# A change to a kernel

A Trainium2 kernel in Tile. Each change is traced through the code before it is run; then its result is given, and at the end why.

## The inputs

From the reference program:

~~~python
D_MODEL = 1024
BATCH = 1
SEQ = 512
DEPTH = 1
MEM_LEN = 256
HG_HEADS = 4
HG_KEY_DIM = 128
HG_VAL_DIM = 128
HG_KW = HG_HEADS * HG_KEY_DIM
HG_VW = HG_HEADS * HG_VAL_DIM
HG_CHUNK = 64
ATT_Q_HEADS = 8
ATT_KV_HEADS = 2
ATT_GROUP = ATT_Q_HEADS // ATT_KV_HEADS
ATT_HEAD_DIM = 64
ATT_QW = ATT_Q_HEADS * ATT_HEAD_DIM
ATT_KVW = ATT_KV_HEADS * ATT_HEAD_DIM
WINDOW = 128
ATT_BLOCK = 128
ROPE_THETA = 500000.0
ROT_DIM = ATT_HEAD_DIM // 4
MEM_HEADS = 4
MEM_HEAD_DIM = D_MODEL // MEM_HEADS
D_FF = 2816
CONV_WIDTH = 3
NORM_EPS = 1e-6
IN_SPLITS = (HG_KW, HG_KW, HG_KW, HG_VW, HG_VW, ATT_QW, ATT_KVW, ATT_KVW, D_MODEL, D_MODEL)
IN_COLS = sum(IN_SPLITS)
SPLIT_IDX = [int(c) for c in np.cumsum(IN_SPLITS)[:-1]]
DEPTH_2 = 2
N_EVEN = (DEPTH_2 + 1) // 2
N_ODD = DEPTH_2 // 2
POOL_WINDOWS = (2, 4, 8, 16)
POOL_GROUPS = len(POOL_WINDOWS)
POOL_DIM = D_MODEL // 2
POOL_GROUP_DIM = POOL_DIM // POOL_GROUPS
MLA_HEADS = 8
QK_NOPE_DIM = D_MODEL // 16
Q_BLOCK = 128
def setup_inputs(seed=0):
    out = dict(first_inputs(seed))
    for name, value in second_inputs(seed + 1).items():
        if name != "x":
            out[name + "_2"] = value
    return out
def setup_inputs(seed=0):
    import zlib
    import numpy as np
    out = dict(_drawn_inputs(seed))
    spreads = {}
    factors = {'norm_mix': 3.517,
     'hg_norm': 5.359,
     'attn_sink': 64.0,
     'norm_mem': 8.0,
     'norm_mem_kv': 8.0,
     'norm_ffn': 2.682,
     'conv_b': 7.71,
     'a_q_a_norm_2': 8.0,
     'a_kv_a_norm_2': 5.766,
     'a_q_head_norm_2': 8.0,
     'a_k_head_norm_2': 8.0,
     'ffn2_norm_2': 7.688,
     'a_pool_scale_2': 7.448}
    for name, (base, spread) in spreads.items():
        noise = np.random.default_rng([zlib.crc32(name.encode()), seed]).standard_normal(out[name].shape)
        drawn = base * np.exp(spread * noise) if base else spread * noise
        out[name] = __import__('jax').numpy.asarray(drawn.astype(out[name].dtype))
    for name, factor in factors.items():
        out[name] = (out[name] * factor).astype(out[name].dtype)
    return out
~~~

## The kernel

This version passes the check below. Parts that the changes do not touch are left out, as marked.

~~~python
from contextlib import ExitStack
import numpy as np
import concourse.bass as bass
import concourse.tile as tile
from concourse import mybir
from concourse._compat import with_exitstack
F32 = mybir.dt.float32
F32R = mybir.dt.float32r
U8 = mybir.dt.uint8
I32 = mybir.dt.int32
AF = mybir.ActivationFunctionType
ALU = mybir.AluOpType
AX = mybir.AxisListType
S = 512
D = 1024
M = 256
NF = 22
HF = NF // 2
EPS = 1e-6
BIG = 3.0e38
TINY = 2.0 ** -60
LEVELS = (32, 16, 8, 4, 2, 1)
PCOLS = {}
# ... lines 24 to 33 left out
NPAR = _n
CCOLS = {}
# ... lines 36 to 39 left out
NCST = _n
NMSK = 32 * 5
def ts(i, n=128):
    return slice(i * n, (i + 1) * n)
@with_exitstack
def two_blocks(ctx: ExitStack, tc: tile.TileContext, a: dict, out: bass.AP, upto=99):
    nc = tc.nc
    one = ctx.enter_context(tc.tile_pool(name="one", bufs=1))
    wp = ctx.enter_context(tc.tile_pool(name="wp", bufs=3))
    tp = ctx.enter_context(tc.tile_pool(name="tp", bufs=3))
    phase = [one]
    def slot(tag, shape=(128, 512), dt=F32, pool=None):
        return (pool or one).tile(list(shape), dt, tag=tag, name=tag)
    def mslot(i):
        return phase[0].tile([128, 520], F32, tag=f"s{i}", name=f"s{i}")
    def tmp(n=512, dt=F32):
        return tp.tile([128, 520], dt, tag="tmp", name="tmp")[:, :n]
    def ctmp(n=512):
        return phase[0].tile([128, 512], F32, tag="ctmp", name="ctmp", bufs=3)[:, :n]
    pcount = [0]
    banks = [None, 0]
    def set_banks(**bufs):
        if banks[0] is not None:
            banks[0].__exit__(None, None, None)
        banks[0] = tc.tile_pool(name="pp", bufs=1, space=bass.MemoryType.PSUM, reuse_waits="tile")
        banks[1] = banks[0].__enter__()
        banks.append(bufs)
    ctx.callback(lambda: banks[0].__exit__(None, None, None))
    def bank(tag):
        bufs = banks[-1]
        tag = tag if tag in bufs else "pc" if "pc" in bufs else "pg"
        return banks[1].tile([128, 512], F32, tag=tag, name=tag, bufs=bufs[tag])
    def psum():
        return bank("pg")
    def cpsum():
        return bank("pc")
    def npsum():
        return bank("pn")
    def opsum():
        return bank("po")
    par = one.tile([128, NPAR], F32, name="par")
    cst = one.tile([128, NCST], F32, name="cst")
    msk = one.tile([128, NMSK], U8, name="msk")
    nc.sync.dma_start(par, a["par"])
    x = [one.tile([128, 512], F32, name=f"x{c}") for c in range(8)]
    def P(name, i, n=1):
        o = PCOLS[name] + i
        return par[:, o:o + n]
    def C(name, n, i=0):
        o = CCOLS[name] + i
        return cst[:, o:o + n]
    ident = C("ident", 128)
    ones = C("ones", 128)
    extra = [None, 0]
    def weights(src, n, view=None):
# ... lines 95 to 99 left out
        wr = pool.tile([128, 1024], F32, tag="wr" + sfx, name="wr", bufs=bufs + (sfx == ""))
        wh = pool.tile([128, 1024], F32R, tag="wh" + sfx, name="wh", bufs=bufs)
        wl = pool.tile([128, 1024], F32R, tag="wl" + sfx, name="wl", bufs=bufs)
        nc.sync.dma_start(wr[:, :n] if view is None else view(wr[:, :n]), src)
        nc.scalar.copy(wh[:, :n], wr[:, :n])
        nc.vector.tensor_tensor(wl[:, :n], wr[:, :n], wh[:, :n].bitcast(F32), ALU.subtract)
        return wh, wl
    def mm3(ps, lh, ll, rh, rl, first, last):
        nc.tensor.matmul(ps, lh, rh, start=first, stop=False)
        nc.tensor.matmul(ps, lh, rl, start=False, stop=False)
        nc.tensor.matmul(ps, ll, rh, start=False, stop=last)
    def split(src, ht, lt):
        nc.scalar.copy(ht, src)
        nc.vector.tensor_tensor(lt, src, ht.bitcast(F32), ALU.subtract)
    def split_g(src, g, ht, lt):
        nc.scalar.activation(ht, src, AF.Copy, scale=g)
        nc.vector.scalar_tensor_tensor(lt, src, g, ht.bitcast(F32), ALU.mult, ALU.subtract)
    def unit(w, n, kc, cols=128):
        return weights(w[n], kc * cols, lambda t: t.rearrange("p (k m) -> p k m", k=kc))
    def project(w, n, kc, ah, al, ps=None, cols=128, w0=None):
        wh, wl = unit(w, n, kc, cols) if w0 is None else w0
        ps = psum() if ps is None else ps
        for k in range(kc):
            mm3(ps, wh[:, ts(k, cols)], wl[:, ts(k, cols)], ah[k], al[k], k == 0, k == kc - 1)
        return ps
    def project2(w, n, kc, ah, al):
        wh, wl = weights(w[n:n + 2].rearrange("n p k m -> p n k m"), 2 * kc * 128,
                         lambda t: t.rearrange("p (n k m) -> p n k m", n=2, k=kc))
        res = []
        for j in range(2):
            ps = psum()
            for k in range(kc):
                o = ts(j * kc + k)
                mm3(ps, wh[:, o], wl[:, o], ah[k], al[k], k == 0, k == kc - 1)
            res.append(ps)
        return res
    class Acc:
        def __init__(self, tag):
            self.t = (phase[0] if tag == "acc2" else one).tile([128, 512], F32, tag=tag, name=tag, bufs=1)
            self.n = 0
        def add(self, src, scale=1.0, last=False, n=512, eng=None):
            if self.n == 0:
                nc.scalar.activation(self.t[:, :n], src, AF.Square, scale=scale)
            else:
                q = tmp(n)
                nc.scalar.activation(q, src, AF.Square, scale=scale)
                (nc.vector if last else eng or nc.gpsimd).tensor_tensor(self.t[:, :n], self.t[:, :n], q, ALU.add)
            self.n += 1
    def keep(n=4):
        keep.i = (keep.i + 1) % 8
        return one.tile([128, 8], F32, tag=f"kp{keep.i}", name="kp")[:, :n]
    keep.i = 0
    def small(n=8):
        return tp.tile([128, 16], F32, tag="sm", name="sm", bufs=12)[:, :n]
    mhalf = one.tile([128, 8], F32, name="mhalf")
    nc.vector.memset(mhalf, -0.5)
    def colsum(src, nt=4, rows=128, ps=None, o=0):
        r = rows if isinstance(rows, slice) else slice(0, rows)
        ps = npsum() if ps is None else ps
        for i in range(nt):
            nc.tensor.matmul(ps[:, o + i:o + i + 1], src[r, ts(i)], ones[r, 0:1], start=True, stop=True)
        return ps
    def rsqrt(ms, n):
        r = keep(n)
        nc.gpsimd.tensor_tensor(r, ms, mhalf[:, :n], ALU.pow)
        return r
    def rstd(src, width, nt=4, rows=128):
        ps = colsum(src, nt, rows)
        ms = small(nt)
        nc.vector.tensor_scalar(ms, ps[:, :nt], 1.0 / width, EPS, ALU.mult, ALU.add)
        return rsqrt(ms, nt)
    def spread_ps(col, nt=4):
        ps = npsum()
        for i in range(nt):
            nc.tensor.matmul(ps[:, ts(i)], col[:, i:i + 1].to_broadcast([128, 128]), ident, start=True, stop=True)
        return ps
    def spread(col, nt=4, tag="rb"):
        ps = spread_ps(col, nt)
        pool, bufs = (one, 2) if tag == "rb" else (phase[0], 1)
        rb = pool.tile([128, 512], F32, tag=tag, name=tag, bufs=bufs)[:, :nt * 128]
        nc.scalar.copy(rb, ps[:, :nt * 128])
        return rb
    xh = [None] * 8
    xl = [None] * 8
    def xtiles(c):
        xh[c] = slot(f"xh{c}", dt=F32R)
        xl[c] = slot(f"xl{c}", dt=F32R)
    class Prep:
        def __init__(self, gain, i0=0):
            self.gain, self.i0 = gain, i0
            self.acc = Acc("acc")
        def operand(self, c):
            xtiles(c)
            split_g(x[c], P(self.gain, self.i0 + c), xh[c], xl[c])
        def __call__(self, c):
            self.operand(c)
            self.acc.add(x[c], last=c == 7)
        def finish_col(self):
            self.col = rstd(self.acc.t, D)
        def finish_row(self):
            self.rb = spread(self.col)
    def hslot(i):
        return slot(f"hh{i}", dt=F32R), slot(f"hl{i}", dt=F32R)
    def residual(ps, c, rb=None, f=1.0):
        if rb is None:
            nc.vector.tensor_tensor(x[c], x[c], ps, ALU.add)
        else:
            t = tmp()
            nc.vector.scalar_tensor_tensor(t, ps, f, rb, ALU.mult, ALU.mult)
            nc.vector.tensor_tensor(x[c], x[c], t, ALU.add)
    def ffn(prep, gate, up, goff, uoff, wd, factor, nxt, conv=False):
        for half in range(2):
            hh, hl = [], []
            for j in range(HF):
                n = half * HF + j
                pg = project(gate, goff + n, 8, xh, xl)
                if n == 0:
                    prep.finish_col()
                pu = project(up, uoff + n, 8, xh, xl)
                if n == 0:
                    prep.finish_row()
                rb = prep.rb
                if conv:
                    g = tmp(514)
                    nc.gpsimd.memset(g[:, 0:1], 0.0)
                    nc.gpsimd.memset(g[:, 513:514], 0.0)
                    nc.vector.tensor_tensor(g[:, 1:513], pg, rb, ALU.mult)
                    y = ctmp()
                    nc.scalar.activation(y, g[:, 0:512], AF.Identity, scale=P("conv_w", n), bias=P("conv_b", n))
                    for k in (1, 2):
                        nc.vector.scalar_tensor_tensor(
                            y, g[:, k:k + 512], P("conv_w", 22 * k + n), y, ALU.mult, ALU.add)
                else:
                    y = ctmp()
                    nc.vector.tensor_tensor(y, pg, rb, ALU.mult)
                nc.scalar.activation(y, y, AF.Silu)
                nc.vector.tensor_tensor(y, y, pu, ALU.mult)
                h, l = hslot((half * HF + j) % 12)
                split(y, h, l)
                hh.append(h)
                hl.append(l)
            for c in range(8):
                ps = psum()
                for k0, k1 in ((0, 6), (6, HF)):
                    kk = half * HF
                    wh, wl = weights(wd[c][:, kk + k0:kk + k1], (k1 - k0) * 128,
                                     lambda t: t.rearrange("p (k m) -> p k m", m=128))
                    for k in range(k0, k1):
                        mm3(ps, wh[:, ts(k - k0)], wl[:, ts(k - k0)], hh[k], hl[k], k == 0, k == HF - 1)
                residual(ps, c, prep.rb, factor)
                if half == 1:
                    nxt(c)
    def dump():
        for c in range(8):
            nc.sync.dma_start(out[ts(c)], x[c])
    def steps(gen, n):
        for _ in range(n):
            if next(gen, gen) is gen:
                return
    mixers = tc.tile_pool(name="mix", bufs=1)
    phase[0] = mixers.__enter__()
    set_banks(pg=3, pc=4, po=1)
    QR, FZF, FZB, GR, QA, KA, VA, GTR, GTA = 0, 4, 8, 12, 16, 20, 21, 22, 30
    win = a["w_in"]
    nc.sync.dma_start(x[0], a["x"][ts(0)])
    w_ka = unit(win, KA, 8)
    for c in range(1, 4):
        nc.sync.dma_start(x[c], a["x"][ts(c)])
    w_va = unit(win, VA, 8)
    for c in range(4, 8):
        nc.sync.dma_start(x[c], a["x"][ts(c)])
    nc.sync.dma_start(cst, a["cst"])
    posi = slot("hh0", dt=I32)
    nc.sync.dma_start(posi, bass.AP(a["positions"].tensor, 0, [[0, 128], [1, 512]]))
    nc.scalar.copy(small(8), mhalf)
    prep = Prep("norm_mix")
    for c in range(8):
        prep.operand(c)
    for c in range(8):
        prep.acc.add(x[c], eng=nc.vector)
    ps_ka = project(win, KA, 8, xh, xl, w0=w_ka)
    prep.finish_col()
    ps_va = project(win, VA, 8, xh, xl, w0=w_va)
    prep.finish_row()
    rb, rcol = prep.rb, prep.col
    cos, sin = slot("hl6"), slot("hl7")
    ang, kq, ta = ctmp(), ctmp(), ctmp()
    nc.vector.tensor_copy(ang, posi)
    nc.vector.tensor_scalar(ang, ang, C("invf", 1), None, ALU.mult)
    nc.vector.tensor_scalar(kq, ang, float(1.0 / (2 * np.pi)), 12582912.0, ALU.mult, ALU.add)
    nc.vector.tensor_scalar(kq, kq, -12582912.0, None, ALU.add)
    c1, c2 = 6.28125, 0.0019340515136718750
    for cc in (c1, c2, float(2 * np.pi - c1 - c2)):
        nc.vector.scalar_tensor_tensor(ang, kq, -cc, ang, ALU.mult, ALU.add)
    pi32 = float(np.float32(3.1415925))
    nc.vector.tensor_scalar(ang, ang, pi32, -pi32, ALU.min, ALU.max)
    nc.scalar.activation(ta, ang, AF.Abs)
    nc.vector.tensor_scalar(ta, ta, -1.0, float(np.pi / 2), ALU.mult, ALU.add)
    nc.scalar.activation(sin, ang, AF.Sin)
    nc.scalar.activation(cos, ta, AF.Sin)
    nc.vector.tensor_scalar(sin, sin, C("sgn", 1), None, ALU.mult)
    lbt = one.tile([128, 32], F32, name="lbt")
    lb, fa, fb = lbt[:, 0:8], lbt[:, 8:16], lbt[:, 16:24]
    for d in range(2):
        l0, l1 = P("lower_bounds", 8 * d, 4), P("lower_bounds", 8 * d + 4, 4)
        mx, e0, e1 = small(4), small(4), small(4)
        nc.vector.tensor_tensor(mx, l0, l1, ALU.max)
        nc.vector.tensor_tensor(e0, l0, mx, ALU.subtract)
        nc.vector.tensor_tensor(e1, l1, mx, ALU.subtract)
        nc.scalar.activation(e0, e0, AF.Exp)
        nc.scalar.activation(e1, e1, AF.Exp)
        nc.vector.tensor_tensor(e1, e1, e0, ALU.add)
        nc.vector.reciprocal(e1, e1)
        nc.vector.tensor_tensor(lb[:, ts(d, 4)], e0, e1, ALU.mult)
    nc.vector.tensor_scalar(fa, lb, -0.5, 0.5, ALU.mult, ALU.add)
    nc.vector.tensor_tensor(fb, lb, fa, ALU.add)
    tinyc = one.tile([128, 1], F32, name="tinyc")
    nc.vector.memset(tinyc, TINY)
    nsink = one.tile([128, 8], F32, name="nsink")
    nc.vector.tensor_scalar(nsink, P("attn_sink", 0, 8), -1.0, None, ALU.mult)
    scan = phase[0].tile([128, 520], F32, name="scan")
    nc.gpsimd.memset(scan, 1.0)
    nc.gpsimd.memset(scan.rearrange("p (c i) -> p c i", i=65)[:, :, 0:1], 0.0)
    SWAP = [(i + 8) % 16 if i < 16 else i for i in range(32)]
    def rotated(ps, dst):
        t, u = tmp(), tmp()
        nc.vector.tensor_tensor(t, ps, rb, ALU.mult)
        nc.vector.stream_shuffle(u, t, SWAP)
        nc.gpsimd.tensor_tensor(t, t, cos, ALU.mult)
        nc.vector.tensor_tensor(u, u, sin, ALU.mult)
        nc.vector.tensor_tensor(dst, t, u, ALU.add)
    va = slot("hl5")
    ka = slot("hl4", dt=F32R)
    kt = ctmp()
    rotated(ps_ka, kt)
    nc.scalar.copy(ka, kt)
    vt = tmp()
    nc.vector.tensor_tensor(vt, ps_va, rb, ALU.mult)
    ps = opsum()
    for i in range(4):
        nc.tensor.transpose(ps[:, ts(i)], vt[:, ts(i)], ident)
    nc.scalar.copy(va, ps)
    qa = []
    for c in range(4):
        t, h, l = tmp(), slot(f"hl{c}", dt=F32R), slot(f"hh{8 + c}", dt=F32R)
        rotated(project(win, QA + c, 8, xh, xl), t)
        split(t, h, l)
        qa.append((h, l))
    kal = slot("hl6", dt=F32R)
    nc.vector.tensor_tensor(kal, kt, ka.bitcast(F32), ALU.subtract)
    mskf = ctmp(NMSK)
    nc.sync.dma_start(mskf, a["msk"])
    nc.vector.tensor_copy(msk, mskf)
    def gla_proj(h):
        b = h % 2
        q = mslot(b)[:, :512]
        t, u = tmp(), tmp()
        nc.vector.tensor_tensor(t, project(win, QR + h, 8, xh, xl), rb, ALU.mult)
        nc.scalar.activation(u, t, AF.Tanh, scale=0.5)
        nc.vector.scalar_tensor_tensor(q, u, 1.0, t, ALU.add, ALU.mult)
        nc.vector.tensor_scalar(q, q, float(0.5 * 128 ** -0.5), None, ALU.mult)
        res = [q]
        yield
        for d, z in ((0, FZF), (1, FZB)):
            t = tmp()
            nc.vector.tensor_tensor(t, project(win, z + h, 8, xh, xl), rb, ALU.mult)
            nc.scalar.activation(t, t, AF.Tanh, scale=0.5)
            i = 4 * d + h
            nc.vector.tensor_scalar(t, t, fa[:, i:i + 1], fb[:, i:i + 1], ALU.mult, ALU.add)
            k = mslot(2 + 2 * d + b)[:, :512]
            nc.vector.tensor_scalar(k, t, -1.0, 1.0, ALU.mult, ALU.add)
            cc = mslot(6 + 2 * d + b)
            cv = cc.rearrange("p (c i) -> p c i", i=65)
            nc.gpsimd.memset(cv[:, :, 0:1], 0.0)
            nc.scalar.activation(cv[:, :, 1:65], t.rearrange("p (c i) -> p c i", i=64), AF.Ln, bias=tinyc)
            nc.vector.tensor_tensor_scan(cc, scan, cc, 0.0, ALU.mult, ALU.add)
            res += [k, cv]
            if d == 1:
                heads[h] = res
            yield
    heads = {}
    def gx(dt=F32):
        return phase[0].tile([128, 512], dt, tag="gx", name="gx", bufs=4)
    def gla_core(h):
        q, kf, cf, kb, cb = heads[h]
        incf, incb = cf[:, :, 1:65], cb[:, :, 0:64]
        s4 = phase[0].tile([128, 2560], F32, tag="big", name="big")
        sd = s4.rearrange("p (a b) -> p a b", b=640)[:, :, 0:128]
        sb = phase[0].tile([128, 128], F32, tag="sb", name="sb", bufs=2)
        sb3 = sb.rearrange("p (a b) -> p a b", b=32)
        def blocks(lt, rt):
            ps = cpsum()
            for i in range(4):
                for j in range(4):
                    o = ts(4 * i + j, 32)
                    nc.tensor.matmul(ps[ts(j, 32), ts(i, 32)], lt[:, o], rt[:, o], start=True, stop=True)
            return ps[:, 0:128]
        ks = ctmp()
        nc.gpsimd.tensor_tensor(ks, kf, kb, ALU.add)
        nc.scalar.copy(sb, blocks(q, ks))
        yield
        for li, m in enumerate(LEVELS):
            nb = 32 // m
            sh = [128, 8, nb, m]
            ka_, qa_ = gx(), gx()
            half = lambda t, s: t.rearrange("p (c b t j) -> p c b t j", c=8, t=2, j=m)[:, :, :, s, :]
            flat = lambda t, s: t.rearrange("p (b t j) -> p b t j", t=2, j=m)[:, :, s, :]
            inner = lambda t, s: t.rearrange("p c (b t j) -> p c b t j", t=2, j=m)[:, :, :, s, :]
            bdf, bdb = [c[:, :, 0:64].rearrange("p c (b j) -> p c b j", j=2 * m)[:, :, :, m:m + 1].to_broadcast(sh)
                        for c in (cf, cb)]
            nc.gpsimd.tensor_tensor(half(ka_, 0), bdf, inner(incf, 0), ALU.subtract)
            nc.gpsimd.tensor_tensor(half(qa_, 1), inner(incf, 1), bdf, ALU.subtract)
            nc.gpsimd.tensor_tensor(half(ka_, 1), inner(incb, 1), bdb, ALU.subtract)
            nc.gpsimd.tensor_tensor(half(qa_, 0), bdb, inner(incb, 0), ALU.subtract)
            nc.scalar.activation(ka_, ka_, AF.Exp)
            nc.scalar.activation(qa_, qa_, AF.Exp)
# ... lines 416 to 418 left out
            if m == 32:
                ps = cpsum()
                for i in range(4):
                    for g in range(4):
                        r, cl = ts(4 * i + g, 32), ts(4 * i + (g ^ 1), 32)
                        nc.tensor.matmul(ps[ts(g, 32), ts(i, 32)], ka_[:, r], qa_[:, cl], start=True, stop=True)
                for g in range(4):
                    nc.scalar.copy(sd[ts(g, 32), :, ts(g ^ 1, 32)],
                                   ps[ts(g, 32), 0:128].rearrange("p (a b) -> p a b", b=32))
            else:
                mk = msk[:, ts(li - 1, 32)].unsqueeze(1).to_broadcast([128, 4, 32])
                nc.vector.copy_predicated(sb3, mk, blocks(ka_, qa_).rearrange("p (a b) -> p a b", b=32))
            yield
        v3 = lambda t: t.rearrange("p (c i) -> p c i", i=64)
        side = []
        exs = []
        for d, k, cv, inc in ((0, kf, cf, incf), (1, kb, cb, incb)):
            ex = phase[0].tile([128, 16], F32, tag="ex", name="ex", bufs=2)
            nc.gpsimd.memset(ex, 0.0)
            t1 = cv[:, :, 64]
            nc.vector.tensor_copy(ex[:, 0:8:4], t1[:, 1:8:4])
# ... lines 440 to 448 left out
            nc.scalar.activation(v3(ea), inc, AF.Exp)
            nc.gpsimd.tensor_tensor(v3(eb), cv[:, :, 64:65].to_broadcast([128, 8, 64]), inc, ALU.subtract)
            nc.scalar.activation(eb, eb, AF.Exp)
            qc, kc = (ea, eb) if d == 0 else (eb, ea)
            nc.vector.tensor_tensor(qc, qc, q, ALU.mult)
            nc.vector.tensor_tensor(kc, kc, k, ALU.mult)
            side.append((kc, qc))
            exs.append(ex)
            yield
        ps = cpsum()
        for i in range(4):
            for d in range(2):
                kc, qc = side[d]
                r, cl = (0, 64) if d == 0 else (64, 0)
                nc.tensor.matmul(ps[r:r + 64, ts(i, 64)], kc[:, i * 128 + r:i * 128 + r + 64],
                                 qc[:, i * 128 + cl:i * 128 + cl + 64], start=True, stop=True)
        for r, cl in ((0, 64), (64, 0)):
            nc.scalar.copy(sd[r:r + 64, :, cl:cl + 64], ps[r:r + 64, 0:256].rearrange("p (a b) -> p a b", b=64))
        yield
        for w, eo in ((128, 0), (256, 8)):
            nb = 512 // (2 * w)
            nbank = 1 if w == 128 else 2
            v4 = lambda t: t.rearrange("p (b t c i) -> p b t c i", b=nb, t=2, i=64)
            pss = [None, None]
            if w == 128:
                pss = [cpsum()] * 2
            for d in range(2):
                kc, qc = side[d]
                first, second = (kc, qc) if d == 0 else (qc, kc)
                xx = ctmp()
                ev = exs[d][:, eo:eo + 8].rearrange("p (b t c) -> p b t c", b=nb, t=2).unsqueeze(4)
                for s, srcs in ((0, first), (1, second)):
# ... lines 481 to 484 left out
                if w == 128:
                    for bb in range(2):
                        ko, qo = (2 * bb, 2 * bb + 1) if d == 0 else (2 * bb + 1, 2 * bb)
                        nc.tensor.matmul(pss[0][:, ts(2 * bb + d)], xx[:, ts(ko)], xx[:, ts(qo)],
                                         start=True, stop=True)
                else:
                    ps = cpsum()
                    ko, qo = (0, 1) if d == 0 else (1, 0)
                    for r in range(2):
                        nc.tensor.matmul(ps[:, ts(r, 256)], xx[:, ts(2 * ko + r)], xx[:, ts(qo, 256)],
                                         start=True, stop=True)
                    o = 2 * ko * 512 + qo * 256
                    nc.scalar.copy(bass.AP(s4.tensor, s4.offset + o, [s4.ap[0], [512, 2], [1, 256]]),
                                   ps.rearrange("p (a b) -> p a b", b=256))
            if w == 128:
                nc.scalar.copy(bass.AP(s4.tensor, s4.offset + 128, [s4.ap[0], [1280, 2], [384, 2], [1, 128]]),
                               pss[0].rearrange("p (a d b) -> p a d b", a=2, d=2))
            yield
        for j in range(4):
            nc.scalar.copy(sd[ts(j, 32), :, ts(j, 32)], sb[ts(j, 32)].rearrange("p (a b) -> p a b", b=32))
        po = cpsum()
        for i in range(4):
            nc.tensor.matmul(po, vr[i][:, ts(h)], s4[:, ts(i, 512)], start=i == 0, stop=i == 3)
        sq = ctmp()
        nc.scalar.activation(sq, po, AF.Square)
        nc.vector.scalar_tensor_tensor(gs[h], po, P("hg_norm", h), gs[h], ALU.mult, ALU.mult)
        rc = rstd(sq, 128)
        yield
        pr = spread_ps(rc)
        nc.vector.scalar_tensor_tensor(gs[h], gs[h], 0.5, pr, ALU.mult, ALU.mult)
        yield
    def softmax_tail(p, offs, den, extra=None):
        rd = small(4)
        if extra is not None:
            nc.vector.tensor_tensor(den, den, extra, ALU.add)
        nc.vector.reciprocal(rd, den)
        for i in range(4):
            o0, o1 = offs[i], offs[i + 1]
            nc.vector.tensor_scalar(p[:, o0:o1], p[:, o0:o1], rd[:, i:i + 1], None, ALU.mult)
    def ptile():
        return phase[0].tile([128, 1280], F32, tag="p", name="p", bufs=2)
    def hcols(n=4):
        return [phase[0].tile([128, 4], F32, tag="hc", name="hc", bufs=8) for _ in range(n)]
    woffs = (0, 256, 640, 1024, 1280)
    def window():
        for c in range(4):
            pts = []
            for half in range(2):
                hd = c + 4 * half
                rows = ts(half, 64)
                p = ptile()
                nm, mx, den, es = hcols(4)
                for i in range(4):
                    lo, hi = max(0, i - 1), min(4, i + 2)
                    n = (hi - lo) * 128
                    sc = cpsum()
                    o = slice(lo * 128, hi * 128)
                    mm3(sc[:, :n], *[t[rows, ts(i)] for t in qa[c]], ka[rows, o], kal[rows, o], True, True)
                    if i in (1, 2):
                        sv = sc[:, :512].rearrange("p (a b) -> p a b", b=256)[:, :, 0:128]
                        mv = C("wm", 256).rearrange("p (a b) -> p a b", b=128)
                    else:
                        sv = sc[:, 128:256] if i == 0 else sc[:, 0:128]
                        mv = C("wm", 128, 128) if i == 0 else C("wm", 128)
                    nc.vector.tensor_tensor(sv, sv, mv, ALU.min)
                    nc.vector.tensor_reduce(mx[:, i:i + 1], sc[:, :n], AX.X, ALU.max)
                    nc.vector.tensor_scalar(nm[:, i:i + 1], mx[:, i:i + 1], -0.125, nsink[:, hd:hd + 1],
                                            ALU.mult, ALU.min)
                    nc.scalar.activation(p[:, woffs[i]:woffs[i] + n], sc[:, :n], AF.Exp, bias=nm[:, i:i + 1],
                                         scale=0.125, accum_out=den[:, i:i + 1])
                    yield
                nc.scalar.activation(es, nm, AF.Exp, bias=P("attn_sink", hd))
                softmax_tail(p, woffs, den, es)
                pts.append(p)
            po = opsum()
            for i in range(4):
                lo, hi = max(0, i - 1), min(4, i + 2)
                n = (hi - lo) * 128
                pbs = []
                for p in pts:
                    pt = cpsum()
                    for j in range(hi - lo):
                        nc.tensor.transpose(pt[:, ts(j)], p[:, woffs[i] + j * 128:woffs[i] + j * 128 + 128], ident)
                    pb = ctmp()
                    nc.scalar.copy(pb[:, :n], pt[:, :n])
                    pbs.append(pb)
                yield
                for j in range(hi - lo):
                    for half in range(2):
                        o = (lo + j) * 128 + 64 * half
                        nc.tensor.matmul(po[ts(half, 64), ts(i)], va[:, o:o + 64], pbs[half][:, ts(j)],
                                         start=j == 0, stop=j == hi - lo - 1)
            t = slot(f"hh{8 + c}")
            nc.scalar.copy(t, po)
            oa.append(t)
            yield
    oa, sgr, sga, gs = [], [], [], []
    def gate(c, base, dst, tag):
        t = slot(tag)
        nc.vector.tensor_tensor(t, project(win, base + c, 8, xh, xl), rb, ALU.mult)
        nc.scalar.activation(t, t, AF.Tanh, scale=0.5)
        dst.append(t)
    def swish2(c):
        t, u = slot(f"hl{8 + c}"), tmp()
        nc.vector.tensor_tensor(t, project(win, GR + c, 8, xh, xl), rb, ALU.mult)
        nc.scalar.activation(u, t, AF.Tanh, scale=0.5)
        nc.vector.scalar_tensor_tensor(t, u, 1.0, t, ALU.add, ALU.mult)
        gs.append(t)
    wgen = window()
    vps = [psum(), psum(), psum(), opsum()]
    for k2 in range(4):
        wh, wl = weights(a["w_in_v"][0][:, 2 * k2:2 * k2 + 2], 1024, lambda t: t.rearrange("p (k m) -> p k m", m=512))
        for kk in range(2):
            k = 2 * k2 + kk
            for i in range(4):
                nc.tensor.matmul(vps[i], xh[k][:, ts(i)], wh[:, ts(kk, 512)], start=k == 0, stop=False)
                nc.tensor.matmul(vps[i], xl[k][:, ts(i)], wh[:, ts(kk, 512)], start=False, stop=False)
                nc.tensor.matmul(vps[i], xh[k][:, ts(i)], wl[:, ts(kk, 512)], start=False, stop=k == 7)
    vr = []
    for i in range(4):
        v = mslot(10 + i)[:, :512]
        nc.scalar.activation(v, vps[i], AF.Copy, scale=rcol[:, i:i + 1])
        vr.append(v)
    pg = gla_proj(0)
    for _ in range(3):
        steps(pg, 1)
        steps(wgen, 4)
    def fillers():
        for h in range(4):
            swish2(h)
            yield
            if h < 3:
                g = gla_proj(h + 1)
                for _ in range(3):
                    steps(g, 1)
                    yield
            if h < 2:
                for c in range(4):
                    gate(4 * h + c, GTR, sgr, f"hh{4 * h + c}")
                    yield
        for c in range(8):
            gate(c, GTA, sga, f"hl{c}")
            yield
    def cores():
        for h in range(4):
            yield from gla_core(h)
    fill, core = fillers(), cores()
    next(fill)
    for n in range(40):
        steps(core, 2)
        if n < 19:
            steps(wgen, 4)
        if n == 19:
            steps(wgen, 99)
        steps(fill, 1)
    yh, yl = [], []
    for c, t in enumerate(oa):
        h, l = slot(f"xh{c}", dt=F32R), slot(f"xl{c}", dt=F32R)
        split(t, h, l)
        yh.append(h)
        yl.append(l)
    for c in range(0, 8, 2):
        for j, ps in enumerate(project2(a["w_br_att"], c, 4, yh[:4], yl[:4])):
            nc.vector.scalar_tensor_tensor(sga[c + j], sga[c + j], 1.0, ps, ALU.add, ALU.mult)
    for c, t in enumerate(gs):
        h, l = slot(f"xh{4 + c}", dt=F32R), slot(f"xl{4 + c}", dt=F32R)
        split(t, h, l)
        yh.append(h)
        yl.append(l)
    kmh, kml = [], []
    macc = Acc("acc2")
    for c2 in range(4):
        t = mslot(c2)[:, :512]
        nc.sync.dma_start(t.rearrange("p (k m) -> p k m", k=2),
                          a["mem"][c2 * 256:(c2 + 1) * 256].rearrange("(k p) m -> p k m", p=128))
        h, l = hslot(8 + c2)
        for j in range(2):
            c = 2 * c2 + j
            o = ts(j, 256)
            split_g(t[:, o], P("norm_mem_kv", c), h[:, o], l[:, o])
            macc.add(t[:, o], n=256, last=c == 7)
            kmh.append(h[:, o])
            kml.append(l[:, o])
    mh, ml = [], []
    for c in range(0, 8, 2):
        for j, ps in enumerate(project2(a["w_br_rec"], c, 4, yh[4:], yl[4:])):
            t = sgr[c + j]
            nc.vector.scalar_tensor_tensor(t, t, 1.0, ps, ALU.add, ALU.mult)
            nc.gpsimd.tensor_tensor(t, t, sga[c + j], ALU.add)
            u = tmp()
            nc.scalar.activation(u, t, AF.Copy, scale=0.5)
            h, l = hslot(c + j)
            split(u, h, l)
            mh.append(h)
            ml.append(l)
    prep = Prep("norm_mem")
    for c in range(8):
        if c == 0:
            kcol = rstd(macc.t, D, nt=2)
        if c == 2:
            krb = spread(kcol, nt=2, tag="rb2")
        residual(project(a["w_mix_out"], c, 8, mh, ml), c)
        prep(c)
    if upto == 1:
        dump()
        mixers.__exit__(None, None, None)
        return
    def rslot(i):
        return phase[0].tile([128, 520], F32R, tag=f"s{i}", name=f"s{i}")[:, :512]
    km = []
    for c in range(8):
        if c % 2 == 0:
            kh, kl = rslot(4 + c // 2), slot(f"hl{c}", dt=F32R)
        ps = psum()
        project(a["w_mem_k"], c, 8, kmh, kml, ps=ps[:, :256])
        t, o = tmp(256), ts(c % 2, 256)
        nc.vector.tensor_tensor(t, ps[:, :256], krb, ALU.mult)
        split(t, kh[:, o], kl[:, o])
        km.append((kh[:, o], kl[:, o]))
    vm = [[None, None], [None, None]]
    vml = phase[0].tile([128, 2560], F32R, tag="big", name="big")
    def mem_values(nn):
        vps = [psum() for _ in range(2)]
        for k2 in range(4):
            wh, wl = weights(a["w_mem_v"][nn][:, 2 * k2:2 * k2 + 2], 1024,
                             lambda t: t.rearrange("p (k m) -> p k m", m=512))
            for kk in range(2):
                k = 2 * k2 + kk
                for i in range(2):
                    nc.tensor.matmul(vps[i], kmh[k][:, ts(i)], wh[:, ts(kk, 512)], start=k == 0, stop=False)
                    nc.tensor.matmul(vps[i], kml[k][:, ts(i)], wh[:, ts(kk, 512)], start=False, stop=False)
                    nc.tensor.matmul(vps[i], kmh[k][:, ts(i)], wl[:, ts(kk, 512)], start=False, stop=k == 7)
            if k2 < 3:
                yield
        for i in range(2):
            vh, vl = rslot(8 + 2 * nn + i), vml[:, ts(2 * nn + i, 512)]
            split_g(vps[i], kcol[:, i:i + 1], vh, vl)
            vm[nn][i] = (vh, vl)
        yield
    moffs = (0, 256, 512, 768, 1024)
    oh, ol, qm = [], [], []
    def mem_q(c):
        t, h, l = tmp(), rslot(c % 4), slot(f"hh{c}", dt=F32R)
        nc.vector.tensor_tensor(t, project(a["w_mem_q"], c, 8, xh, xl), prep.rb, ALU.mult)
        split(t, h, l)
        qm.append((h, l))
    def mem_head(hd):
        p = ptile()
        nm, den = hcols(2)
        for i in range(4):
            sc = cpsum()
            for j in range(2):
                h, l = qm[2 * hd + j]
                mm3(sc[:, :256], h[:, ts(i)], l[:, ts(i)], *km[2 * hd + j], j == 0, j == 1)
            nc.vector.tensor_reduce(nm[:, i:i + 1], sc[:, :256], AX.X, ALU.max)
            nc.vector.tensor_scalar(nm[:, i:i + 1], nm[:, i:i + 1], -0.0625, None, ALU.mult)
            nc.scalar.activation(p[:, ts(i, 256)], sc[:, :256], AF.Exp, bias=nm[:, i:i + 1], scale=0.0625,
                                 accum_out=den[:, i:i + 1])
            if i % 2:
                yield
        softmax_tail(p, moffs, den)
        yield
        pts = []
        for mt in range(2):
            pt = cpsum()
            for i in range(4):
                nc.tensor.transpose(pt[:, ts(i)], p[:, i * 256 + mt * 128:i * 256 + mt * 128 + 128], ident)
            pb = gx(F32R), gx(F32R)
            split(pt, *pb)
            pts.append(pb)
            yield
        for j in range(2):
            col = hd * 256 + j * 128
            po = cpsum()
            for mt in range(2):
                mm3(po, *[v[:, ts(col % 512 // 128)] for v in vm[col // 512][mt]], *pts[mt], mt == 0, mt == 1)
            h, l = hslot(2 * hd + j)
            split(po, h, l)
            oh.append(h)
            ol.append(l)
            yield
    prep.finish_col()
    steps(mem_values(0), 99)
    prep.finish_row()
    mem_q(0)
    mem_q(1)
    def fillers():
        for c in range(2, 5):
            mem_q(c)
            yield
        g = mem_values(1)
        for _ in range(2):
            steps(g, 2)
            yield
        for c in range(5, 8):
            mem_q(c)
            yield
    fill = fillers()
    for hd in range(4):
        g = mem_head(hd)
        while True:
            if next(g, g) is g:
                break
            if next(g, g) is g:
                break
            steps(fill, 1)
    prep = Prep("norm_ffn")
    for c in range(8):
        residual(project(a["w_mem_o"], c, 8, oh, ol), c)
        prep(c)
    if upto == 2:
# ... lines 796 to 799 left out
    class Prep2(Prep):
        def __init__(self):
            self.acc = Acc("acc")
            self.acc2 = Acc("acc2")
            self.gg = one.tile([128, 8], F32, name="gg")
            nc.vector.tensor_tensor(self.gg, P("final_norm", 0, 8), P("ffn1_norm_2", 0, 8), ALU.mult)
        def __call__(self, c):
            xtiles(c)
            split_g(x[c], self.gg[:, c:c + 1], xh[c], xl[c])
            self.acc.add(x[c], last=c == 7)
            self.acc2.add(x[c], scale=P("final_norm", c), last=c == 7)
        def finish_col(self):
            self.r1 = r1 = rstd(self.acc.t, D)
            ps = colsum(self.acc2.t)
            ms = small(4)
            nc.vector.tensor_tensor(ms, r1, r1, ALU.mult)
            nc.vector.tensor_tensor(ms, ms, ps[:, :4], ALU.mult)
            nc.vector.tensor_scalar(ms, ms, 1.0 / D, EPS, ALU.mult, ALU.add)
            self.col = keep(4)
            nc.vector.tensor_tensor(self.col, r1, rsqrt(ms, 4), ALU.mult)
        def finish_row(self):
            self.rb = spread(self.col)
            rb1 = spread(self.r1, tag="rb2")
            for c in range(8):
                nc.vector.scalar_tensor_tensor(x[c], x[c], P("final_norm", c), rb1, ALU.mult, ALU.mult)
    def network():
        pool = tc.tile_pool(name="net", bufs=1, reuse_waits="tile")
        phase[0] = extra[0] = pool.__enter__()
        set_banks(pg=7, pn=1)
        return pool
    def network_end(pool):
        pool.__exit__(None, None, None)
        extra[0] = None
# ... lines 833 to 849 left out
    mixers = tc.tile_pool(name="mix2", bufs=1, reuse_waits="tile")
    phase[0] = mixers.__enter__()
    set_banks(pg=2, pc=4, pn=1, po=1)
    zw = a["a_w_in_2"]
    tq, tk, tk2 = mslot(0)[:, :512], mslot(1)[:, :512], mslot(2)[:, :512]
    nc.sync.dma_start(tq, a["rot_q"])
    nc.sync.dma_start(tk[64:128], a["rot_k"][:, 0:512])
    nc.sync.dma_start(tk2[64:128], a["rot_k"][:, 512:1024])
    def latent(n0, nch, gname, tags, accname):
        hs, ls = [], []
        acc = Acc(accname)
        for c in range(nch):
            ps = project(zw, n0 + c, 8, xh, xl)
            h = slot(tags[2 * c], dt=F32R, pool=None if tags[2 * c][0] == "h" else phase[0])
            l = slot(tags[2 * c + 1], dt=F32R, pool=None if tags[2 * c][0] == "h" else phase[0])
            split_g(ps, P(gname, c), h, l)
            acc.add(ps, last=True)
            hs.append(h)
            ls.append(l)
        return hs, ls, acc
    def lat_col(acc, width):
        ps = colsum(acc.t)
        ms = small(4)
        nc.vector.tensor_tensor(ms, r1sq, ps[:, :4], ALU.mult)
        nc.vector.tensor_scalar(ms, ms, 1.0 / width, EPS, ALU.mult, ALU.add)
        c = keep(4)
        nc.vector.tensor_tensor(c, r1, rsqrt(ms, 4), ALU.mult)
        return c
# ... lines 878 to 884 left out
    kvcol = lat_col(kvacc, 256)
    kps = project(a["a_w_rope_2"], 0, 8, xh, xl)
    kvb = spread(kvcol, tag="rb2")
    kr0, ksq, kr = mslot(3)[:, :512], mslot(4)[:, :512], mslot(5)[:, :512]
    up = slice(64, 128)
    nc.vector.tensor_tensor(kr0[up], kps[up], prep.rb[up], ALU.mult)
# ... lines 891 to 901 left out
    wh, wl = weights(a["a_w_kv_v_2"][0], 1024, lambda t: t.rearrange("p (k m) -> p k m", m=512))
    vv = []
    for i in range(4):
        ps = psum()
        for k in range(2):
            mm3(ps, kvh[k][:, ts(i)], kvl[k][:, ts(i)], wh[:, ts(k, 512)], wl[:, ts(k, 512)], k == 0, k == 1)
        v = mslot(6 + i)[:, :512]
        nc.scalar.activation(v, ps, AF.Copy, scale=kvcol[:, i:i + 1])
        vv.append(v)
# ... lines 911 to 935 left out
    qt, kt, qs, sqs = {}, {}, {}, {}
    def q_proj(hd):
        ps = psum()
        project(a["a_w_q_up_2"], hd, 3, qh_, ql_, ps=ps)
        sq = gx()
        nc.scalar.activation(sq[0:96], ps[0:96], AF.Square)
        t = mslot((1, 2, 3)[hd % 3])[:, :512]
        nc.vector.scalar_tensor_tensor(t, ps, P("qh", 0), tq, ALU.mult, ALU.mult)
        qt[hd], sqs[hd] = t, [sq]
    def k_proj(pr):
        ps = project(a["a_w_kv_k_2"], pr, 2, kvh, kvl)
        for half in range(2):
            hd = 2 * pr + half
            t = mslot((11, 12, 13, 14)[hd % 4])[:, :512]
            nc.vector.tensor_tensor(t[0:64], ps[ts(half, 64)], kvb[ts(half, 64)], ALU.mult)
            sq = gx()
            nc.scalar.activation(sq[0:64], t[0:64], AF.Square)
            kt[hd] = t
            sqs[hd, 1] = sq
    def norm_col(hd):
        pc = colsum(sqs[hd][0], rows=96)
        colsum(sqs[hd, 1], rows=64, ps=pc, o=4)
        ms = small(8)
        nc.vector.tensor_tensor(ms[:, 0:4], qcol2, pc[:, 0:4], ALU.mult)
        nc.vector.tensor_tensor(ms[:, 4:8], pc[:, 4:8], krs, ALU.add)
        nc.vector.tensor_scalar(ms, ms, 1.0 / 96, EPS, ALU.mult, ALU.add)
        rr = phase[0].tile([128, 8], F32, tag="rr", name="rr", bufs=4)
        nc.gpsimd.tensor_tensor(rr, ms, mhalf[:, :8], ALU.pow)
        qs[hd] = rr
    def norm_row(hd):
        rr = qs[hd]
        c = phase[0].tile([128, 4], F32, tag="qs", name="qs", bufs=4)
        nc.vector.tensor_tensor(c, rr[:, 0:4], qcol, ALU.mult)
        nc.vector.tensor_scalar(c, c, float(96 ** -0.5), None, ALU.mult)
        qs[hd] = c
        pk = spread_ps(rr[:, 4:8])
        t = kt[hd]
        nc.vector.scalar_tensor_tensor(t[0:64], t[0:64], P("kh", 0)[0:64], pk[0:64], ALU.mult, ALU.mult)
        nc.vector.tensor_tensor(t[up], kr[up], pk[up], ALU.mult)
    ath, atl = [None] * 8, [None] * 8
    soft = {}
    def score(hd, i):
        if hd not in soft:
            soft[hd] = (phase[0].tile([128, 1280], F32, tag="p", name="p", bufs=3), *hcols(2))
        p, nm, den = soft[hd]
        n = (i + 1) * 128
        sc = cpsum()
        nc.tensor.matmul(sc[:, :n], qt[hd][:, ts(i)], kt[hd][:, :n], start=True, stop=True)
        nc.vector.tensor_tensor(sc[:, ts(i)], sc[:, ts(i)], C("wm", 128, 128), ALU.min)
        nc.vector.tensor_reduce(nm[:, i:i + 1], sc[:, :n], AX.X, ALU.max)
        nc.vector.tensor_scalar(nm[:, i:i + 1], nm[:, i:i + 1], qs[hd][:, i:i + 1], -1.0, ALU.mult, ALU.mult)
        nc.scalar.activation(p[:, coffs[i]:coffs[i] + n], sc[:, :n], AF.Exp, bias=nm[:, i:i + 1],
                             scale=qs[hd][:, i:i + 1], accum_out=den[:, i:i + 1])
# ... lines 989 to 992 left out
        po, pbs = pos[pr], []
        for half in range(2):
# ... lines 995 to 1001 left out
        for half in range(2):
# ... lines 1003 to 1008 left out
    def pool_out(g):
        wph, wpl = weights(a["a_w_pool_2"][:, g], 128)
        ps = psum()
        mm3(ps, wph[:, :128], wpl[:, :128], *pool_in[g], True, True)
        ath[g], atl[g] = hslot(g)
        split_g(ps, P("a_pool_scale_2", g), ath[g], atl[g])
# ... lines 1015 to 1094 left out
        pb = project(cw, c, 8, xh, xl)
# ... lines 1096 to 1105 left out
    def last(c):
        nc.sync.dma_start(out[ts(c)], x[c])
    ffn(prep, a["ffn2_w_gate_2"], a["ffn2_w_up_2"], NF, NF, a["ffn2_w_down_2"][1], 0.5, last)
    network_end(net)
def _fm(w):
    k, n = w.shape
    return np.ascontiguousarray(w.reshape(k // 128, 128, n // 128, 128).transpose(2, 1, 0, 3))
def _mv(w):
    k, n = w.shape
    return np.ascontiguousarray(w.reshape(k // 128, 128, n // 512, 512).transpose(2, 1, 0, 3))
# ... lines 1116 to 1118 left out
    def put(name, v):
        v = np.asarray(v, f)
        cst[:, CCOLS[name]:CCOLS[name] + v.shape[1]] = v
# ... lines 1122 to 1151 left out
    def put(name, v):
        v = v.reshape(-1, 128).T
        par[:, PCOLS[name]:PCOLS[name] + v.shape[1]] = v
# ... lines 1155 to 1196 left out
def kernel(**inputs):
    import concourse.bacc as bacc
    from concourse.bass_utils import run_bass_kernel_spmd
    arrays = _layout(inputs)
    nc = bacc.Bacc("TRN2", target_bir_lowering=False, num_devices=1, dynamic_dma_scratch_size=1024)
    aps = {k: nc.dram_tensor(f"in_{k}", v.shape, mybir.dt.from_np(v.dtype), kind="ExternalInput").ap()
           for k, v in arrays.items()}
    out = nc.dram_tensor("out_x", (D, S), F32, kind="ExternalOutput").ap()
    with tile.TileContext(nc) as tc:
        two_blocks(tc, aps, out)
    res = run_bass_kernel_spmd(nc, [{f"in_{k}": v for k, v in arrays.items()}], core_ids=[0])
    return np.ascontiguousarray(res.results[0]["out_x"].T)[None]
~~~

## The check

Each version is built for the chip and then run in the instruction-level simulator with its race detector on. The run must end, and the outputs must be finite and agree with the reference within bounds. A version can fail by a data race, a semaphore race, a deadlock, NaN or inf, wrong values, a read of memory that it has not written, or a refusal by the build. The simulator fills memory that was never written with NaN and refuses most reads of bytes that still belong to an earlier tile. Tile gives a tile its slot at its first write; tiles of one tag take their slots in the order in which the code first writes them, while other ready work may be reordered; a deadlock over slots is found when the kernel is built. The race detector takes semaphore waits and drains, with what follows from them, as order. Queue order serves between TensorE's matmuls and transposes, except in the row-tile case below; on another engine it does not order a compute instruction's write after an earlier compute instruction's read, whatever the distance. It also counts as data races, when nothing orders them, two engines on one PSUM bank and 32-partition quadrant, reads included; two matmuls from different row tiles of one tiling mode into one bank and quadrant; and two Pool instructions in which different Q7 cores both read or both write the same 16 partitions, the cores being counted from each operand's start partition. A wait on an engine's compute instruction covers its earlier compute instructions. Most reads of SBUF or PSUM bytes last written under another tensor's name are refused, padding included.

## Change 1, to the kernel above

~~~diff
--- before.py
+++ after.py
@@ -330,9 +330,8 @@
         nc.vector.tensor_tensor(dst, t, u, ALU.add)
     va = slot("hl5")
     ka = slot("hl4", dt=F32R)
-    kt = ctmp()
+    kt = mslot(0)[:, :512]
     rotated(ps_ka, kt)
-    nc.scalar.copy(ka, kt)
     vt = tmp()
     nc.vector.tensor_tensor(vt, ps_va, rb, ALU.mult)
     ps = opsum()
@@ -341,12 +340,9 @@
     nc.scalar.copy(va, ps)
     qa = []
     for c in range(4):
-        t, h, l = tmp(), slot(f"hl{c}", dt=F32R), slot(f"hh{8 + c}", dt=F32R)
-        rotated(project(win, QA + c, 8, xh, xl), t)
-        split(t, h, l)
+        h, l = slot(f"hl{c}", dt=F32R), slot(f"hh{8 + c}", dt=F32R)
+        rotated(project(win, QA + c, 8, xh, xl), l.bitcast(F32))
         qa.append((h, l))
-    kal = slot("hl6", dt=F32R)
-    nc.vector.tensor_tensor(kal, kt, ka.bitcast(F32), ALU.subtract)
     mskf = ctmp(NMSK)
     nc.sync.dma_start(mskf, a["msk"])
     nc.vector.tensor_copy(msk, mskf)
@@ -605,6 +601,10 @@
         v = mslot(10 + i)[:, :512]
         nc.scalar.activation(v, vps[i], AF.Copy, scale=rcol[:, i:i + 1])
         vr.append(v)
+    kal = slot("hl6", dt=F32R)
+    split(kt, ka, kal)
+    for h, l in qa:
+        split(l.bitcast(F32), h, l)
     pg = gla_proj(0)
     for _ in range(3):
         steps(pg, 1)
@@ -670,11 +670,9 @@
         for j, ps in enumerate(project2(a["w_br_rec"], c, 4, yh[4:], yl[4:])):
             t = sgr[c + j]
             nc.vector.scalar_tensor_tensor(t, t, 1.0, ps, ALU.add, ALU.mult)
-            nc.gpsimd.tensor_tensor(t, t, sga[c + j], ALU.add)
-            u = tmp()
-            nc.scalar.activation(u, t, AF.Copy, scale=0.5)
+            (nc.vector if c == 6 else nc.gpsimd).tensor_tensor(t, t, sga[c + j], ALU.add)
             h, l = hslot(c + j)
-            split(u, h, l)
+            split_g(t, 0.5, h, l)
             mh.append(h)
             ml.append(l)
     prep = Prep("norm_mem")
~~~

### Trace

1. The diff, hunk by hunk.
   - Hunk 1: `kt` moves from tag `ctmp` (3 slots) to `mslot(0)`, tag `s0`, one slot of [128, 520] F32 in pool `mix`. The early `nc.scalar.copy(ka, kt)` is removed.
   - Hunk 2: the four query tiles no longer pass through a `tmp`; `rotated` writes into `l.bitcast(F32)`, tags `hh8`..`hh11`. The early `kal` (tag `hl6`) and its subtract are removed.
   - Hunk 3: after the `vr` loop, `kal` is taken on `hl6`, followed by `split(kt, ka, kal)` and four `split(l.bitcast(F32), h, l)`.
   - Hunk 4: in the `w_br_rec` loop, the add goes to VectorE for c == 6. The `u = tmp()` and its scaled copy are removed, and `split_g(t, 0.5, h, l)` reads `t` directly into `hslot(c + j)`.

2. Hunk 1, slot `s0`. Who else uses it? `gla_proj(0)` takes `q = mslot(b)[:, :512]` with b = 0, so it has the same tag with one slot. The first write of `kt` is the last add of `rotated(ps_ka, kt)`. Its last readers are the scalar copy and the vector subtract of `split(kt, ka, kal)`. `pg = gla_proj(0)` is made after that split and is stepped later still, so `q` is first written after all readers of `kt` in code order. The slot passes on cleanly. The columns read are 0..511, all written by `rotated`, so the padding 512..519 is not touched.

3. `ka` on `hl4`: the tile object is created early and first written at the moved split. Does another `hl4` tile come in between? The query loop takes `hl0`..`hl3`, `va` takes `hl5`, and the `hl{c}` gates run in `fillers`, which starts after `pg`. Nothing intervenes.

4. `kal` on `hl6`, which `cos` held. The readers of `cos` are the `nc.gpsimd.tensor_tensor(t, t, cos, ALU.mult)` lines of five `rotated` calls, for the key and c = 0..3. All stand before the new place of `kal`, so `cos` can be released. `window` reads `kal` as a closure name. `wgen = window()` is created before the assignment, but a generator runs no body until `steps(wgen, 4)`, which follows it. The name is bound in time.

5. The query tiles, c = 0: `rotated` writes 512 F32 columns of `l` (`hh8`) through a bitcast of the same tensor. Then `nc.scalar.copy(ht, src)` reads them into `h` (`hl0`), and VectorE subtracts `h` from `l` in place. Could the in-place write overtake ScalarE's read? The subtract also reads `h`, which the scalar copy produces, so it waits for that copy. That wait covers the copy's read of `l`. Input and output of the subtract are the same elements at the same addresses, and a two-tensor fp32 operation has only the 1× mode by the Trainium skill's VectorE page, so no second port writes ahead. The round from `rotated`'s write to the reads is a same-engine read-after-write for the subtract, for which Tile generates the semaphore. c = 3 (`hl3`, `hh11`) goes alike. The later `slot(f"hh{8 + c}")` in `window` is first written after `qa[c]` has been read.

6. Is the F32 write into an F32R tile a matter for the build? The last writer before the matmuls in `mm3` is the F32R output of `split`, so the operand the TensorEngine reads was produced as F32R. Whether the builder looks at every writer is not shown; no verdict rests on it.

7. Hunk 4, the arithmetic. `split_g` computes `AF.Copy` with scale 0.5 into `h`, then `t * 0.5 - h` into `l`. Halving is exact short of underflow, so the values match the old route through `u`. The VectorE add for c == 6 covers j = 0 and 1, meaning channels 6 and 7, on SBUF operands starting at partition 0. That is legal.

8. Hunk 4, the slots. Where does `t` live? `t = sgr[c + j]`, and `sgr` is filled by `gate(4 * h + c, GTR, sgr, f"hh{4 * h + c}")` for h = 0 and 1. So sgr[0] is on tag `hh0`, sgr[3] on `hh3`, and sgr[7] on `hh7`. `gate` obtains it with `slot(tag)`, which allocates from `one`, opened with `bufs=1`. Each tag has one slot.

9. Where does `h` live? `hslot(c + j)` returns `slot(f"hh{i}", dt=F32R), slot(f"hl{i}", dt=F32R)`. First trip, c = 0 and j = 0: `t` is the old tile of `hh0` and `h` is a new tile of `hh0`. Middle trip, c = 2 and j = 1: both on `hh3`. Last, c = 6 and j = 1: both on `hh7`. The tags agree on all eight trips.

10. Run c = 0, j = 0 by hand. `t` is updated by the two adds and holds the only slot of `hh0`. The next instruction is `nc.scalar.activation(ht, src, AF.Copy, scale=g)` with `ht` = the new `hh0` tile and `src` = `t`. This is the first write of `h`, so it must be given the slot, which is free only when `t` is released. A release depends on all accessors of the tile. The accessors of `t` include this activation, which reads it, and after it `nc.vector.scalar_tensor_tensor(lt, src, g, ht.bitcast(F32), ...)`, which reads `t` again and also needs `h`. So the activation waits for a release that waits for the activation.

11. Could something open the cycle? In the removed code, `nc.scalar.activation(u, t, AF.Copy, scale=0.5)` was the last reader of `t`; its output was in a `tmp` slot, so `hh0` was freed before `split(u, h, l)` first wrote `h`. With `u` gone, no instruction ends the life of `t` before `h` starts. `hh0` has no second slot, and reordering other ready work frees nothing, since the two accessors are the very ones in the cycle. `tag=` is passed explicitly, so the differing dtype does not give a separate slot.

12. The `hl` side for completeness: `sga[c + j]` is on `hl{c + j}`, as is `l`. Its last reader is the add into `t`, which precedes the first write of `l`. That handover alone would go through; channel 6 on VectorE changes nothing there.

13. Weighing. The moves of `kt`, `ka`, `kal` and the query splits hold: their slots pass on after the last reader and their reads are of written bytes. The unresolved builder question of step 6 stands far below a cycle that follows from printed lines. The cycle on `hh0` is present on every schedule, at the first of the eight channels, and would be met while the kernel is built, before any value is computed. The forecast is a slot deadlock.

Verdict before the run: it deadlocks (chance of passing: 3 in 100).

### Result

The version deadlocked.

~~~text
DeadlockException: Deadlock detected!
Tile hh0_3869 (needed by I-3871, InstActivation from kernel.py::115) is waiting for a slot of tag 'hh0' (without tag= or offset=, a tile's tag is its name) of pool 'one' (bufs=1); all of that tag's slots are held by hh0_1432.
Tile hh1_3875 (needed by I-3877, InstActivation from kernel.py::115) is waiting for a slot of tag 'hh1' (without tag= or offset=, a tile's tag is its name) of pool 'one' (bufs=1); all of that tag's slots are held by hh1_1540.
Tile hh2_3913 (needed by I-3915, InstActivation from kernel.py::115) is waiting for a slot of tag 'hh2' (without tag= or offset=, a tile's tag is its name) of pool 'one' (bufs=1); all of that tag's slots are held by hh2_1655.
Tile hh3_3919 (needed by I-3921, InstActivation from kernel.py::115) is waiting for a slot of tag 'hh3' (without tag= or offset=, a tile's tag is its name) of pool 'one' (bufs=1); all of that tag's slots are held by hh3_1769.
Tile hh4_3957 (needed by I-3959, InstActivation from kernel.py::115) is waiting for a slot of tag 'hh4' (without tag= or offset=, a tile's tag is its name) of pool 'one' (bufs=1); all of that tag's slots are held by hh4_2349.
Tile hh5_3963 (needed by I-3965, InstActivation from kernel.py::115) is waiting for a slot of tag 'hh5' (without tag= or offset=, a tile's tag is its name) of pool 'one' (bufs=1); all of that tag's slots are held by hh5_2413.
Tile hh6_4001 (needed by I-4003, InstActivation from kernel.py::115) is waiting for a slot of tag 'hh6' (without tag= or offset=, a tile's tag is its name) of pool 'one' (bufs=1); all of that tag's slots are held by hh6_2474.
Tile wh_4140 (needed by I-4143, InstTensorCopy from kernel.py::104) is waiting for a slot of tag 'wh' (without tag= or offset=, a tile's tag is its name) of pool 'wp' (bufs=3); all of that tag's slots are held by wh_4020, wh_4057, wh_4101.
[cut]
~~~

## Trying a fix

Steps 9 to 11 found this: hh0_3869 is `h`, I-3871 is the activation in `split_g`, and hh0_1432 is `t`; hh1 to hh6 repeat it. The repair can end `t` before `h` starts; sending the add into a `tmp` does so without the scaled copy.

~~~diff
--- before.py
+++ after.py
@@ -671,7 +671,8 @@
             t = sgr[c + j]
             nc.vector.scalar_tensor_tensor(t, t, 1.0, ps, ALU.add, ALU.mult)
-            (nc.vector if c == 6 else nc.gpsimd).tensor_tensor(t, t, sga[c + j], ALU.add)
+            u = tmp()
+            (nc.vector if c == 6 else nc.gpsimd).tensor_tensor(u, t, sga[c + j], ALU.add)
             h, l = hslot(c + j)
-            split_g(t, 0.5, h, l)
+            split_g(u, 0.5, h, l)
             mh.append(h)
             ml.append(l)
~~~

The add becomes the last accessor of `t` and of `sga[c + j]`, so both slots free before `h` and `l` are written. `u` takes one of the three existing `tmp` slots, as the original did, so space is unchanged, and `split_g` ends its life. The remaining risk is a fault that the deadlock hid, chiefly the F32 write into the F32R query tiles or the delayed splits. Both look sound, so passing is likely. Chance of passing: 88 in 100.

The patched version was refused by the build.

~~~text
DOES NOT COMPILE: [INTERNAL_ERROR] [NCC_INLA001] Unhandled exception with message: === BIR verification failed ===
Reason: Instruction output is consumed by FP32r matmult I-650 but is not rounded to FP32r
Instruction: I-337
Opcode: TensorTensor
Instruction Source: (TensorTensor: I-337)Source Kernel "kernel:"File "kernel.py",line 330
Output index: 0
Argument AP:
Access Pattern: [[512,128],[1,512]]
Offset: 0
Memory Location: {hh8_299}@SB<0,72448>(128x2048)#Internal DebugInfo: <hh8_299||[128, 512]>
[cut]
~~~

### A second try, on top of the first

The deadlock on `hh0` is gone; the build now shows a fault that it hid. I-337 is the last add of `rotated`, at line 330, whose destination for c = 0 is `l.bitcast(F32)`. That writes plain F32 into hh8_299, which the FP32r matmult I-650 consumes. The later subtract in `split` does round into the same tile, but the refusal names the earlier writer, so the question left open in step 6 is answered. Hunk 2 set this off; `hh9` to `hh11` have the same slip. The raw queries need F32 tiles until the delayed splits. Tags `s1` to `s4` serve: `gla_proj` first writes them after those splits, they already exist in pool `mix`, and the splits stay where the change put them. Three `tmp` slots could not hold four queries.

~~~diff
--- before.py
+++ after.py
@@ -339,8 +339,9 @@
         nc.tensor.transpose(ps[:, ts(i)], vt[:, ts(i)], ident)
     nc.scalar.copy(va, ps)
-    qa = []
+    qa, qf = [], []
     for c in range(4):
-        h, l = slot(f"hl{c}", dt=F32R), slot(f"hh{8 + c}", dt=F32R)
-        rotated(project(win, QA + c, 8, xh, xl), l.bitcast(F32))
+        t, h, l = mslot(1 + c)[:, :512], slot(f"hl{c}", dt=F32R), slot(f"hh{8 + c}", dt=F32R)
+        rotated(project(win, QA + c, 8, xh, xl), t)
+        qf.append(t)
         qa.append((h, l))
     mskf = ctmp(NMSK)
@@ -604,6 +605,6 @@
     kal = slot("hl6", dt=F32R)
     split(kt, ka, kal)
-    for h, l in qa:
-        split(l.bitcast(F32), h, l)
+    for t, (h, l) in zip(qf, qa):
+        split(t, h, l)
     pg = gla_proj(0)
     for _ in range(3):
~~~

Every writer of the query operands now has an F32R output, and `ka`, `kal` and the `split_g` outputs already had one. The raw queries are fully written in columns 0 to 511 and last read by `split` before `gla_proj(0)` takes `s2` and `s4`; `s1` and `s3` are taken later. No slot is added. A further fault hidden by the refusal is possible in the simulated run, but none follows from the printed lines, so a pass is likely. Chance of passing: 91 in 100.

The patched version passed the check.

The check passes with both patches, and the patched version was not run on a chip. The patch cures both faults for the check. It gives up writing the queries straight into `l` and one `tmp` fewer per channel; `s2` and `s4` now pass on after query splits. The `scalar_tensor_tensor` before the add could have written the `tmp` instead. "Both look sound" in the first forecast was false of the F32 write. No run tested a hunk alone.

## Why change 1 failed

Two rules decide the case. A tile gets its slot at its first write, by the check's statement, and with `bufs=1` neither that write nor any instruction that has to wait for it may access the slot's old tile. Before the change, the scaled copy `nc.scalar.activation(u, t, AF.Copy, scale=0.5)` was the last reader of `t`, so `split(u, h, l)` could take the slot.

The second rule comes from the build's refusal: a `TensorTensor` whose output an FP32r matmult consumes has to round to FP32r. A later rounding write into the same tile did not satisfy it here. Before the change, `rotated` wrote the queries into an F32 `tmp`, and `h` and `l` were written by `split` alone, with F32R outputs.

On a chip. The build stops while the instructions are being ordered, so no program exists and nothing reaches a chip.

The trace in hindsight. Step 10 decided the first run: the activation "waits for a release that waits for the activation". Steps 8 and 9, which put both tiles on one tag for all eight channels, hold.

Step 13 is wrong where it says that "the query splits hold". Step 6 had asked the right question and left it without a verdict; the run after the first patch answered it, for the builder refused the F32 write although the last writer was F32R.

The patched version passed with the moves of `kt`, `ka` and `kal` as steps 2 to 4 traced them, and with the query splits at their new place but from F32 tiles. The in-place subtract of step 5 was never run.

To carry over. When an intermediate copy between an old tile and its successor is removed, compare their tags and the tag's `bufs` (the tile's own `bufs=` where it is given, else the pool's): with one slot, the instruction that first writes the successor must not access the old tile, nor may any instruction that has to wait for that write. When a tile feeds an FP32r matmul, check the output dtype of all its writers, not only the last.
